# A change to a kernel

A Trainium2 kernel in raw Bass. Each change is traced through the code before it is run; then its result is given, and at the end why.

## The inputs

From the reference program:

~~~python
D_MODEL = 1024
BATCH = 1
SEQ = 1024
DEPTH = 1
D_MIX = D_MODEL
ATT_HEADS = 8
ATT_KV_HEADS = 2
ATT_HEAD_DIM = D_MIX // 16
ATT_WIDTH = ATT_HEADS * ATT_HEAD_DIM
ATT_KV_WIDTH = ATT_KV_HEADS * ATT_HEAD_DIM
WINDOW = 128
MLSTM_HEADS = 4
MLSTM_WIDTH = D_MIX - ATT_WIDTH
MLSTM_HEAD_DIM = MLSTM_WIDTH // MLSTM_HEADS
MLSTM_CHUNK = 64
QK_CONV_WIDTH = 4
IN_COLS = ATT_WIDTH + 2 * ATT_KV_WIDTH + 4 * MLSTM_WIDTH + 2 * MLSTM_HEADS
X_HEADS = 4
X_HEAD_DIM = D_MODEL // X_HEADS
MEM_LEN = 256
D_FF = 2816
FFN_CONV_WIDTH = 3
RMS_EPS = 1e-6
NEG_BIG = -1e30
CHUNK = 64
HEAD_DIM = 64
D_RWKV = 512
D_ATT = 512
D_MIX_2 = D_RWKV + D_ATT
N_RWKV_HEADS = D_RWKV // HEAD_DIM
N_ATT_HEADS = D_ATT // HEAD_DIM
LORA_W = 64
LORA_A = 64
N_LEFT_CHUNKS = 8
BAND = (N_LEFT_CHUNKS + 1) * CHUNK
REL_CLIP = 128
N_REL = CHUNK + REL_CLIP
GN_EPS = 64e-5
D_SHIFT = 4 * D_RWKV + LORA_W + LORA_A
D_IN = D_SHIFT + 4 * D_ATT
_drawn_inputs = setup_inputs
def setup_inputs(seed=0):
    out = dict(first_inputs(seed))
    for name, value in second_inputs(seed + 1).items():
        if name != "x":
            out[name + "_2"] = value
    return out
def setup_inputs(seed=0):
    import zlib
    import numpy as np
    out = dict(_drawn_inputs(seed))
    spreads = {}
    factors = {'norm_mix_g': 6.933,
     'conv_qk_b': 41.621,
     'attn_sinks': 38.528,
     'norm_xattn_g': 8.0,
     'norm_mem_g': 8.0,
     'norm_ffn_g': 3.826,
     'conv_ffn_b': 5.488,
     'norm_final_g': 2.873,
     'b_ada_2': 4.604,
     'w2_2': 5.276,
     'k_k_2': 200.0,
     'k_a_2': 17.404,
     'lnx_g_2': 12.647,
     'lnx_b_2': 64.0,
     'q_norm_g_2': 22.724,
     'k_norm_g_2': 22.964,
     'rel_bias_2': 30.922}
    for name, (base, spread) in spreads.items():
        noise = np.random.default_rng([zlib.crc32(name.encode()), seed]).standard_normal(out[name].shape)
        drawn = base * np.exp(spread * noise) if base else spread * noise
        out[name] = jnp.asarray(drawn.astype(out[name].dtype))
    for name, factor in factors.items():
        out[name] = (out[name] * factor).astype(out[name].dtype)
    return out
~~~

## The kernel

This version passes the check below. Parts that the changes do not touch are left out, as marked.

~~~python
from contextlib import ExitStack
import concourse.bass as bass
from concourse import mybir
F32 = mybir.dt.float32
F32R = mybir.dt.float32r
TOTAL = 52736
ALU = mybir.AluOpType
ACT = mybir.ActivationFunctionType
AX = mybir.AxisListType
MUL, ADD, SUB, MAX, MIN = ALU.mult, ALU.add, ALU.subtract, ALU.max, ALU.min
EH = 0.6065306597126334
SC = 0.25 * 128.0 ** -0.5
NSLOT = 4
# ... lines 14 to 17 left out
    at = 0
# ... lines 19 to 31 left out
W0 = G0 + NSLOT * 2048
WN = sum(PIECES[3:])
class Signals:
    def __init__(self, take):
        self.take, self.sems, self.n, self.value, self.marks, self.strict = take, {}, {}, {}, {}, False
# ... lines 37 to 40 left out
    def on(self, name, *event, by=1):
        self.n[name] = self.n.get(name, 0) + by
        assert self.value.setdefault((name, *event), self.n[name]) == self.n[name], (name, event)
        return self.sem(name), by
    def also(self, name, *event):
        assert self.value.setdefault((name, *event), self.n[name]) == self.n[name], (name, event)
    def at(self, name, *event):
        assert not self.strict or (name, *event) in self.value, (name, event)
        return self.sem(name), self.value.get((name, *event), 1)
    def mark(self, engine, name):
        self.marks[engine, name] = {n: v for n, v in self.n.items() if n.endswith("." + engine)}
    def upto(self, engine, name):
        assert not self.strict or (engine, name) in self.marks, (engine, name)
        return [(self.sem(n), v) for n, v in self.marks.get((engine, name), {}).items()]
    def each(self, events):
        out = []
        for e in events:
            out += self.upto(*e[1:]) if e[0] == "upto" else [self.at(*e)]
        return out
# ... lines 60 to 67 left out
    def __init__(self, eng):
        self.eng, self.seen = eng, {}
    def wait_ge(self, sem, value):
        if self.seen.get(id(sem), 0) < value:
            self.seen[id(sem)] = value
            self.eng.wait_ge(sem, value)
class Places:
    given = []
    def __init__(self, items):
        self.free = [[i, [], 0.0] for i in items]
    def take(self):
        return tuple(self.free.pop(0)[0:2])
    def give(self, item, *events):
        self.free.append([item, list(events), 0.0])
        Places.given.append(self.free[-1])
    def soonest(self, n, never):
        return self.free[n - 1][2] if len(self.free) >= n else never
def v3(ap, k):
    return ap.rearrange("p (k n) -> p k n", k=k)
# ... lines 87 to 100 left out
class Memory:
    def __init__(self, nc, ctx, d):
        self.SB, self.SR, self.d = [], [], d
        for i, n in enumerate(PIECES):
            with nc.sbuf_tensor(f"SB{i}", [128, n], F32) as t:
                self.SB.append(t)
            self.SR.append(ctx.enter_context(nc.sbuf_tensor(f"SR{i}", [128, n], F32R)))
        self.PS = ctx.enter_context(nc.psum_tensor("PS", [128, 4096], F32))
        self.spill = nc.dram_tensor("spill", (1024, 1024), F32, kind="Internal").ap()
        self.spilled = self.spill.rearrange("(k p) n -> p k n", p=128)
        self.asides = nc.dram_tensor("asides", (53 * 128, 512), F32, kind="Internal").ap()
        at = 0
        self.fixed = {}
        for name, n in (("cols", NCOLS), ("rows", NROWS), ("cst", NCST), ("mod", 24), ("gs2", 8), ("small", NSMALL)):
            self.fixed[name] = self.SB[0][:, at:at + n]
            at += n
        assert at == X0
        self.mod, self.gs2, self.small = (self.fixed[n] for n in ("mod", "gs2", "small"))
        self.I = self.cs("I")
        self.XT = v3(self.SB[1][:, :], 8)
        self.first()
        self.second()
# ... lines 123 to 129 left out
    def f32(self, a, n):
        return self.seen(self.SB, a, n)
# ... lines 132 to 135 left out
    def col(self, name, i=0, n=1):
        o = COLS[name][0] + i
        return self.fixed["cols"][:, o:o + n]
    def row(self, name, a=0, b=None):
        o, w = ROWS[name]
        return self.fixed["rows"][:, o + a:o + (w if b is None else b)]
    def cs(self, name, a=0, b=None):
        o, w = CST[name]
        return self.fixed["cst"][:, o + a:o + (w if b is None else b)]
    def pair(self, b):
        return self.PS[:, 1024 * b:1024 * b + 1024]
    def bank(self, b):
        return self.PS[:, 512 * b:512 * b + 512]
    def parts(self, a, b, n=512):
        hi, lo = ([self.f32r(o + k * n, n) for k in range(8)] for o in (a, b))
# ... lines 151 to 161 left out
    def first(self):
        work, f32, small = self.work, self.f32, self.small
        self.xh = [[f32(X0 + 4096 * h + 512 * k, 512) for k in range(8)] for h in range(2)]
        self.xs = [[self.XT[:, k, 512 * h:512 * h + 512] for k in range(8)] for h in range(2)]
# ... lines 166 to 187 left out
        self.memT = [work(28672 + 256 * k, 256) for k in range(8)]
# ... lines 189 to 192 left out
        self.HA0, self.HX = self.parts(W0 + 4096, W0), self.parts(X0, X0 + 4096)
        self.MX = [self.parts(W0 + 18432, W0 + 18432 + 4096), self.parts(W0, W0 + 4096)]
# ... lines 195 to 200 stand in the diff
                                       for g, o in ((self.f32r, 512), (self.f32r, 0), (f32, 0)))
    def second(self):
        work, f32, small = self.work, self.f32, self.small
# ... lines 204 to 220 left out
        self.lo, self.hsq = work(31746, 512), work(32258, 512)
        self.mun = small[:, 512:529]
# ... lines 223 to 235 left out
        hs = lambda h: slice(512 * h, 512 * h + 512)
# ... lines 237 to 239 left out
class Job:
    def __init__(self, name, w, c0, cn, count, src, ready, step, drain, N=512, K=8, cut=8, rows=128, dst=None,
                 view=None, func=ACT.Copy, scale=1.0, wait=(), half=0, base=0):
        self.name, self.w, self.c0, self.cn, self.count, self.src, self.ready = name, w, c0, cn, count, src, ready
        self.step, self.drain, self.N, self.K, self.cut, self.rows, self.dst = step, drain, N, K, cut, rows, dst
        self.view, self.func, self.scale, self.half, self.base = view or (lambda ps: ps), func, scale, half, base
        self.wait = wait if callable(wait) else lambda t: list(wait)
        self.staged, self.aside = {}, dst == "aside"
# ... lines 248 to 257 stand in the diff
        self.dst, self.l2, self.late = dst, l2, list(late)
def normed(tag):
    return lambda k: [("rms.v", "lo", tag, k)]
def tables(m):
# ... lines 262 to 264 left out
    hs = lambda h: slice(512 * h, 512 * h + 512)
    UP = lambda e, name: [("upto", e, name)]
    for h in range(2):
        src, ok = (m.HA0, m.HX)[h], normed(f"mix{h}")
# ... lines 269 to 282 left out
        job(f"out{h}", d["w_out"], 0, 128, 8, m.MX[h], lambda k, h=h: [("mix.v", "lo", h, k)], "add", "gemm.v",
            cut=4, dst=lambda t, h=h: m.xs[h][t], wait=lambda t, h=h: [(f"xr{h}", 0)], half=h)
        job(f"q{h}", d["wq"], 0, 128, 8, m.H2[h], normed(f"x{h}"), "copy", "gemm.a", cut=2,
            dst=lambda t, h=h: m.qx[:, t, hs(h)], wait=UP("pe", "kv0"))
# ... lines 287 to 289 left out
        job(f"ug{h}", d["w_up"], 0, 128, 22, m.HB, normed(f"ffn{h}"), "conv_f", "gemm.a", half=h,
# ... lines 291 to 297 stand in the diff
        for j in range(4):
            for name, c0, step, drain in (("bq", 2176, "copy", "gemm.a"), ("bk", 2688, "copy", "gemm.a"),
                                          ("bg", 3712, "swish", "gemm.v")):
                job(f"{name}{h}{j}", w, c0 + 128 * j, 128, 1, src, ok, step, drain, cut=1, half=h, dst="aside")
        for name, c0, count, dst, base in (("lo", 2048, 1, [[m.lo], [m.lo]], 16), ("r", 0, 4, m.rr, 0), ("k", 512, 4, m.kk, 4),
# ... lines 303 to 305 left out
            else:
                job(f"{name}{h}", w, c0, 128, count, src, ok, "shift", "gemm.a", cut=1 if h else 2, half=h, base=base,
                    wait=([("pre.pe", "kn", 3)] if name in "kv" else UP("pe", "gemm0")) if h else UP("pe", "down1"),
                    dst=lambda t, dst=dst, h=h: dst[h][t])
        job(f"fin{h}", d["w_out2"], 0, 128, 8, m.OP2[h], lambda k, h=h: [("fin.v", "lo", h, k)], "out", "gemm.v",
            cut=8 if h else 2, half=h)
    job("kx", d["wkv"], 0, 128, 8, m.HM, normed("mem"), "copy", "gemm.a", N=256, dst=lambda t: m.kx[:, t, :],
        wait=UP("pe", "kv0"))
    for c in range(2):
        job(f"vx{c}", d["wkv"], 1024 + 512 * c, 512, 2, m.HM, normed("mem"), "copy", "gemm.a",
            dst=lambda t, c=c: m.vx[:, t, 512 * c:512 * c + 512], wait=UP("pe", "kv0"))
# ... lines 317 to 338 stand in the diff
            m.kk[h], lambda j, h=h: [("shift.v", "o", f"k{h}", j)],
            [("hs.pe", "o", "qk13", 1)] if h else UP("pe", "down1"),
            lambda j: m.col("kk", j), m.kn[h], 448, l2=True,
            late=[("seq.v", "yr", 2), ("seq.pe", "out", 2), ("seq.pe", "y", 2, 1)] if h else [])
# ... lines 343 to 348 left out
def chain(*streams):
    rest = []
    for g in streams:
        ended = False
        while not ended:
            steps, ended = advance(g)
            if isinstance(steps, float):
                yield steps
                continue
            rest += steps
            if not ended:
                yield rest
                rest = []
    return rest
# ... lines 363 to 367 left out
        steps = []
# ... lines 369 to 377 left out
        steps, ended = advance(main)
# ... lines 379 to 386 left out
    rest = yield from partly(main, side, n)
    yield rest
    return (yield from side)
def work(step):
# ... lines 391 to 403 left out
        return [("pe", 0.1 + 0.55 * min(5, x[1] + 1) / 5), ("a", 0.2 + 0.6 * min(5, x[1] + 1) / 5)]
# ... lines 405 to 411 stand in the diff
        wide = 1.0 if x[0] else 0.55
# ... lines 413 to 428 left out
    return {
        "av_t": [("pe", 0.7), ("a", 0.6)],
        "slab": [("a", 1.05), ("v", 1.22)], "ev_copy": [("a", 0.6)], "ev_swish": [("a", 0.6), ("v", 0.75)],
# ... lines 432 to 439 stand in the diff
        "pre_x": [("pe", 0.44), ("a", 0.6)], "pre_ar": [("pe", 0.95), ("v", 1.38)], "pre_mm": [("pe", 0.48), ("v", 0.84)],
# ... lines 441 to 448 left out
class Order:
    def __init__(self, m):
        self.m = m
        self.jobs, self.norms, self.heads = tables(m)
        self.steps, self.slabs, self.last = [], [], {}
        self.stage, self.stores, self.tile = Places(range(8)), [], 0
        self.yb, self.pending = {}, []
        self.busy, self.now, self.done = dict.fromkeys(("pe", "v", "a", "g"), 0.0), 0.0, set()
        self.pairs, self.banks = Places([0, 1]), Places([4, 5, 6, 7])
        self.stats = self.conv = 0
        self.wall = None
        self.compose()
    def emit(self, *steps):
        self.steps += steps
# ... lines 463 to 467 left out
    def together(self, main, side, n=1):
        self.run(weave(main, side, n))
    def placed(self, step, ready):
        last = None
        for engine, us in work(step):
# ... lines 473 to 508 left out
    def room(self, *needs):
        while True:
            t = max([p.soonest(n, self.now + 0.5) for p, n in needs], default=0.0)
            if t <= self.now:
                return
            yield t
    def after(self, *names):
        while not self.done.issuperset(names):
            yield self.now + 0.5
    def mark(self, name):
        self.steps.append(("mark", name))
    def slab(self, w, k0, kn, c0, cn, parts=True):
# ... lines 521 to 528 left out
        steps = []
# ... lines 530 to 534 left out
    def drained(self, j, t, b, q):
        self.banks.give(b, (j.drain, "ev", j.name, t))
        if j.aside:
            i, free = self.stage.take()
            j.staged[t] = (self.m.staging[i], free, i)
            if j.name[:2] not in ("bq", "bk"):
                event = {"shift": ("shift.a", "silu") if j.name[0] == "g" else ("shift.v", "o")}.get(j.step, (j.drain, "ev"))
                self.store(i, j, t, *event, j.name, t)
        if j.step in ("conv_m", "conv_f", "shift"):
            self.conv += 1
            if j.step == "conv_m":
                self.pending += [("conv_t", j, t), ("conv_o", j, t)]
            return ("ev_" + j.step, j, t, b, q, self.conv - 1)
        return ("ev_" + j.step, j, t, b, q)
# ... lines 549 to 572 left out
        steps = self.stored(j.aside)
        for k0 in range(0, 8, kn):
# ... lines 575 to 587 left out
    def rms(self, tag, room=lambda *needs: ()):
        n = self.norms[tag]
        yield [("rms_sq", tag)]
        yield [("rms_add", tag, 0)]
        yield [("rms_add", tag, 1), ("rms_add", tag, 2)]
        yield from room((self.banks, 1))
        b, free = self.banks.take()
        self.banks.give(b, ("rms.v", "mean", tag))
# ... lines 596 to 602 stand in the diff
                yield steps
                steps = []
        self.pairs.give(b, ("rms.v", "o", tag, 7))
        self.done.add(tag)
        return steps
    def ada(self):
# ... lines 609 to 627 left out
        b, free = self.pairs.take()
        p, pfree = self.P.take()
        st = self.stat()
# ... lines 631 to 638 left out
        b, free = self.pairs.take()
# ... lines 640 to 644 left out
        b, free = self.banks.take()
# ... lines 646 to 663 left out
        b, free = self.pairs.take()
# ... lines 665 to 670 left out
        b, free = self.banks.take()
# ... lines 672 to 699 left out
    def begun(self):
        j, held = self.jobs["aq0"], []
        p, free = self.pairs.take()
        for t in range(4):
            b, bfree = self.banks.take()
# ... lines 705 to 713 stand in the diff
            yield [("rms_out", "mix0", 2 * t, p), ("rms_out", "mix0", 2 * t + 1, p)]
        self.done.add("normed")
# ... lines 716 to 719 left out
        b, free = self.banks.take()
# ... lines 721 to 732 left out
    def flagged(self, name, *steps):
        self.done.add(name)
        yield list(steps)
# ... lines 736 to 741 left out
        b, free = self.pairs.take()
        p, pfree = self.P.take()
        st = self.stat()
# ... lines 745 to 752 left out
        b, free = self.pairs.take()
# ... lines 754 to 758 left out
        b, free = self.pairs.take()
# ... lines 760 to 781 left out
    def ffn(self, half):
        for t in range(23):
            if t < 22:
                yield from self.gemmT(f"ug{half}", t, 1)
# ... lines 786 to 802 stand in the diff
        b, free = places.take()
# ... lines 804 to 817 left out
        before = f"qk{h}{j - 1}" if j else "qk03" if h else "kk0"
        self.heads[tag] = Scaling(tl, lambda i: [("gemm.a", "ev", got[i].name, 0)],
                                  [("hs.pe", "o", before, 1 if h or j else 3)],
                                  lambda i: m.col(("qng", "kng")[i]), tl, 480, late=[("shift.v", "qng")])
# ... lines 822 to 824 left out
    def norms_qk(self, h):
        for j in range(4):
            yield from self.norm_qk(h, j)
        self.done.add(f"qk{h}")
    def projs(self, h):
        for j in range(4):
            for name in ("bq", "bk", "bg"):
                yield from self.gemmT(f"{name}{h}{j}")
        yield from self.gemmN(f"av{h}2")
# ... lines 834 to 844 left out
        banks = [(2 * got[a * (n > 3)][0] + a * (n < 4), got[a * (n > 3)][1]) for a in range(2)]
        p = [self.P.take() for _ in range(2)]
        st = self.stat()
        for i, (b, free) in enumerate(got):
# ... lines 849 to 887 left out
        b, free = places.take()
# ... lines 889 to 954 left out
        b, free = P8.take()
# ... lines 956 to 972 left out
    def outs(self):
        for cp in range(8):
# ... lines 975 to 981 stand in the diff
            self.split_pairs()
            self.done.add("consts")
            yield from self.after("k0")
        else:
            yield from self.after(("seq", 2), "k1", "qk1")
        yield (yield from self.head_norm(f"kk{half}", self.eight))
        yield from self.after(f"r{half}")
        yield from self.prepare(half, self.eight)
        self.done.add(f"prep{half}")
        if half:
            for i in range(2):
                self.P.give(3 + i, ("hs.pe", "o", "kk1", 3), ("lora.pe", 1, 3), ("prep.v", "9", 1, 3))
                self.PT.give(2 + i, ("hs.pe", "o", "kk1", 3), ("lora.pe", 1, 3), ("upto", "v", "gemm1"))
    def lora_of(self, half):
        if half:
            yield from self.after("lo1", "clear", ("read", 3))
        else:
            yield from self.after("consts", "lo0")
        yield from self.lora(half, self.eight)
# ... lines 1001 to 1025 left out
    def compose(self):
# ... lines 1027 to 1029 left out
        self.busy.update(pe=14.0, v=25.0, a=24.0)
        T, N = self.gemmT, self.gemmN
# ... lines 1032 to 1052 left out
        self.mark("up0")
        self.together(T("down0"), self.rms("ffn1"))
# ... lines 1055 to 1067 stand in the diff
        units = [(j, n) for j in range(4) for n in range(8)]
        self.flow(chain(self.projs(1), T("g1"), T("lo1"), self.clear(), T("r1"), self.after(("read", 3)), T("k1"), T("v1"), self.opens()),
# ... lines 1070 to 1072 left out
        self.banks = self.eight
        for i, free, _ in self.pairs.free:
# ... lines 1075 to 1077 left out
        fin = T("fin0")
# ... lines 1079 to 1082 left out
def tensor_program(pe, w, m, S, o):
    on, at, bank, pair, cs = S.on, S.at, m.bank, m.pair, m.cs
# ... lines 1085 to 1088 left out
        _, k0, kn, _, cn, _ = o.slabs[q]
        out = bank(b)[0:j.rows, 0:j.N]
        whi, wlo = m.slot_hi(q % NSLOT, kn, cn), m.slot_lo(q % NSLOT, kn, cn)
        hi, lo = j.src[0:2]
# ... lines 1093 to 1104 left out
    def mmN(j, got, q, ka, kb):
        _, k0, kn, _, cn, _ = o.slabs[q]
        whi, wlo = m.slot_hi(q % NSLOT, kn, cn), m.slot_lo(q % NSLOT, kn, cn)
        w.wait_ge(*at("split.v", q))
        for t, (b, free) in enumerate(got):
# ... lines 1110 to 1114 left out
            for k in range(ka, kb):
                hi, lo = j.src[0][k][:, sl], j.src[1][k][:, sl]
                for e in S.each(j.ready(k)):
                    w.wait_ge(*e)
                pe.matmul(out, hi, whi[:, k - k0, :], start=(k == 0), stop=False)
# ... lines 1120 to 1132 stand in the diff
        w.wait_ge(*at("ada.a", "c"))
# ... lines 1134 to 1153 left out
    def win_s(n, jp, b, free, p, pfree, st):
        W = 256 if n else 128
# ... lines 1156 to 1208 left out
        for q, (src, ready) in enumerate(((c1, ("gates.v", "c1")), (iR, ("gates.a", "ws")), (fR, ("gates.a", "em")))):
# ... lines 1210 to 1296 left out
    def cross_o(n, b, free, q):
# ... lines 1298 to 1303 left out
        for t in range(8):
            for kt in range(2):
                c = (t // 2 * 2 + kt) * 128
                i = pe.matmul(pair(b)[:, t * 128:(t + 1) * 128], m.vx[:, kt, t * 128:(t + 1) * 128],
# ... lines 1308 to 1320 stand in the diff
        n = 2 * len(s.src)
# ... lines 1322 to 1335 left out
    def band_s(j, n, banks, p, st):
        W = 128 * min(5, n + 1)
        k0 = (n + 1) * 128 - W
        q_, k_ = m.atts[j % 2]
        w.wait_ge(*at(f"bl{j % 2}", j))
        for _, free in banks:
# ... lines 1342 to 1386 left out
        half = cp // 4
# ... lines 1388 to 1502 left out
    def seq_out(cp, b, free):
        w.wait_ge(*at("seq.g", "y", cp))
        for e in S.each(free):
            w.wait_ge(*e)
# ... lines 1507 to 1513 stand in the diff
              pre_ar=pre_ar, pre_mm=pre_mm, pre_kn=pre_kn, pre_v=pre_v, pre_up=pre_up, pre_add=pre_add, pre_turn=pre_turn,
# ... lines 1515 to 1519 left out
def vector_program(v, w, m, S, o):
    on, at, bank, pair, small = S.on, S.at, m.bank, m.pair, m.small
    split = [0]
# ... lines 1523 to 1534 left out
        hi, lo, _, to, _ = m.RAW
        def low(i):
            w.wait_ge(*at("raw.a", "hi", i))
            v.tensor_tensor(lo[i], to[i], hi[i].bitcast(F32), SUB).then_inc(*on("raw.v", "lo", i))
        w.wait_ge(*at("cols", 0))
        w.wait_ge(*at(f"xp{k // 2}", 0))
        v.tensor_scalar(to[k], m.xh[0][k], m.col("g_mix", k), None, MUL).then_inc(*on("raw.v", "g", k))
# ... lines 1542 to 1600 left out
        v.tensor_tensor(m.glo[t], g, m.ghi[t].bitcast(F32), SUB).then_inc(*on("ffn.v", "lo", j.half, t))
# ... lines 1602 to 1627 left out
    def rms_add(tag, i):
        n = o.norms[tag]
        part = lambda k, c: n.squares[:, k * n.T:(k + c) * n.T]
        if i < 2:
            w.wait_ge(*at("rms.a", "sq", tag, 4 * i + 3))
            v.tensor_tensor(part(4 * i, 2), part(4 * i, 2), part(4 * i + 2, 2), ADD).then_inc(*on("rms.v", "add", tag, i))
        else:
            w.wait_ge(*at("rms.v", "add", tag, 1))
# ... lines 1636 to 1653 stand in the diff
        def low(i):
# ... lines 1655 to 1668 stand in the diff
        if n:
            w.wait_ge(*at("ada.pe", "t", n - 1))
        v.tensor_copy(m.arow, bank(b)[:, 0:64]).then_inc(*on("ada.v", "row", n))
    def ada_t(n, b, free):
        ps, t = half(n % 2), n // 2 * 4
        w.wait_ge(*at("ada.pe", "t", n))
        w.wait_ge(*at("cols", 0))
        v.tensor_tensor(m.mod[ps, t:t + 4], bank(b)[ps, 0:4], m.col("b_ada", t, 4)[ps, :], ADD).then_inc(*on("ada.v", "mod", n))
# ... lines 1677 to 1686 left out
        bias = v3(m.alib[:, 1024 * jp:1024 * jp + 1024], 4)[:, :, 256 - W:256]
# ... lines 1688 to 1809 left out
        hi, lo = m.MX[h][0:2]
        w.wait_ge(*at("mix.a", "hi", h, k))
        v.tensor_tensor(lo[k], m.mixs[k][:, 512 * h:512 * h + 512], hi[k].bitcast(F32), SUB).then_inc(*on("mix.v", "lo", h, k))
# ... lines 1813 to 1833 left out
        v.tensor_tensor(crossed(1, n), h8(pair(b)), crossed(0, n).bitcast(F32), SUB).then_inc(*on("cross.v", "lo", n))
# ... lines 1835 to 1837 left out
        st = small[:, s.at:s.at + n]
# ... lines 1839 to 1844 left out
            v.tensor_scalar(st, bank(b)[:, 0:n], 1.0 / 64, 1e-6, MUL, ADD).then_inc(*on("hs.v", "mean", tag))
# ... lines 1846 to 1862 left out
    def band_s(j, n, banks, p, st):
        W = 128 * min(5, n + 1)
# ... lines 1865 to 1960 left out
    def pre_kn(cp, got):
        KN = m.per[cp % 2]["KN"]
# ... lines 1963 to 1969 left out
        both = lambda x: x.unsqueeze(1).unsqueeze(1).to_broadcast([128, 2, 4, 64])
# ... lines 1971 to 1990 left out
            v.tensor_tensor(T, h4(bank(got[a][0])[:, 0:256]), T, ADD).then_inc(*on("pre.v", "T", cp, l, a))
# ... lines 1992 to 2023 left out
        y, st = m.ych[cp % 2], small[:, 672 + 16 * (cp % 2):688 + 16 * (cp % 2)]
# ... lines 2025 to 2038 left out
        st = small[:, 672 + 16 * (cp % 2):688 + 16 * (cp % 2)]
# ... lines 2040 to 2044 left out
        y, st = m.ych[cp % 2], small[:, 672 + 16 * (cp % 2):688 + 16 * (cp % 2)]
# ... lines 2046 to 2054 left out
    def fin_part(h, k, mark):
        hi, lo = m.OP2[h]
        w.wait_ge(*at("fin.a", "hi", h, k))
# ... lines 2058 to 2064 stand in the diff
              band_y=band_y, mun=mun, prep_a=prep_a, prep_b=prep_b, prep_bon=prep_bon, pre_ar=pre_ar,
              pre_mm=pre_mm, pre_kn=pre_kn, pre_i=pre_i, pre_t0=pre_t0, pre_up=pre_up, pre_turn=pre_turn, pre_add=pre_add, seq_0=seq_0, seq_x=seq_x, seq_z=seq_z,
# ... lines 2067 to 2070 left out
def scalar_program(a, w, m, S, o):
    on, at, bank, pair, small = S.on, S.at, m.bank, m.pair, m.small
    split = [0]
# ... lines 2074 to 2090 left out
        src = j.view(bank(b)[0:j.rows, 0:j.cn if j.cn != 128 else j.N])
        a.activation(j.dst(t), src, j.func, scale=j.scale).then_inc(*on("gemm.a", "ev", j.name, t))
# ... lines 2093 to 2096 left out
        a.activation(j.dst(t), bank(b), ACT.Tanh, scale=0.5).then_inc(*on("gemm.a", "tanh", j.name, t))
# ... lines 2098 to 2103 left out
        hi, n = m.RAW[0], o.norms["mix0"]
# ... lines 2105 to 2119 left out
        a.activation(m.tmp, j.dst(t), ACT.Tanh, scale=0.5).then_inc(*on("conv.a", "tanh", j.name, t))
# ... lines 2121 to 2130 left out
    def ev_shift(j, t, b, q, c):
# ... lines 2132 to 2135 left out
        if j.name[0] == "g":
            w.wait_ge(*at("shift.v", "o", j.name, t))
            a.activation(j.dst(t), j.dst(t), ACT.Silu).then_inc(*on("shift.a", "silu", j.name, t))
# ... lines 2139 to 2142 left out
    def rms_sq(tag):
        n = o.norms[tag]
        for e in S.each(n.free):
            w.wait_ge(*e)
# ... lines 2147 to 2166 stand in the diff
            i = a.activation(m.c32[k], m.col("c", k).to_broadcast([128, 32]), ACT.Silu)
        i.then_inc(*on("ada.a", "c"))
    def stats(st, G):
        return [small[:, 128 + 32 * st + k * G:128 + 32 * st + (k + 1) * G] for k in range(4)]
    def av_t(h, b, free):
        w.wait_ge(*at("win.pe", "av", h))
        a.activation(m.avt[:, 4 * h:4 * h + 4, :], v3(bank(b), 4), ACT.Copy).then_inc(*on("win.a", "av", h))
    def win_x(n, jp, p, st):
        W = 256 if n else 128
# ... lines 2176 to 2248 left out
    def cross_t(n, b, free, p, q, qfree):
# ... lines 2250 to 2252 left out
        a.activation(m.PTv2[q][:, 0:512], pair(b)[:, 0:512], ACT.Copy).then_inc(*on("cross.a", "pt", n))
    def cross_o(n, b, free, q):
        hi = v3(m.f32r(W0 + (0 if n // 4 else 8192), 4096), 8)[:, :, 128 * (n % 4):128 * (n % 4) + 128]
# ... lines 2256 to 2258 left out
        a.activation(hi, h8(pair(b)), ACT.Copy).then_inc(*on("cross.a", "hi", n))
# ... lines 2260 to 2268 stand in the diff
        st = small[:, s.at:s.at + n]
        if s.l2:
            w.wait_ge(*at("hs.pe", "sum", tag, len(s.src) - 1))
            a.activation(st, bank(b)[:, 0:n], ACT.Sqrt).then_inc(*on("hs.a", "root", tag))
        else:
            w.wait_ge(*at("hs.v", "mean", tag))
            a.activation(st, st, ACT.Sqrt).then_inc(*on("hs.a", "root", tag))
# ... lines 2276 to 2281 left out
    def band_t(j, n, a_, b, free, p, q, qfree):
        W = 128 * min(5, n + 1)
# ... lines 2284 to 2338 left out
    def seq_var(cp):
        st = small[:, 672 + 16 * (cp % 2):688 + 16 * (cp % 2)]
        w.wait_ge(*at("seq.v", "v2", cp))
        a.activation(st[:, 8:16], st[:, 8:16], ACT.Sqrt).then_inc(*on("seq.a", "root", cp))
    def fin_part(h, k, mark):
        for e in ("pe", "v", "a"):
            for x in S.upto(e, mark):
                w.wait_ge(*x)
# ... lines 2347 to 2353 stand in the diff
              seq_u=seq_u, seq_sq=seq_sq, seq_var=seq_var, fin_part=fin_part)
# ... lines 2355 to 2357 left out
def gpsimd_program(g, w, m, S, o):
    on, at = S.on, S.at
    def load():
        g.memset(m.mva[:, :, :, 128:129], 1.0).then_inc(*on("ones.g", 0))
# ... lines 2362 to 2624 left out
~~~

## The check

Each version is built for the chip and then run in the instruction-level simulator with its race detector on. The run must end, and the outputs must be finite and agree with the reference within bounds. A version can fail by a data race, a semaphore race, a deadlock, NaN or inf, wrong values, a read of memory that it has not written, or a refusal by the build. The simulator fills memory that was never written with NaN and refuses most reads of bytes that still belong to an earlier tile.

## Change 1, to the kernel above

~~~diff
--- before.py
+++ after.py
@@ -195,6 +195,7 @@
         self.HB, self.HA = self.parts(W0 + 8192, W0 + 8192 + 4096), self.parts(W0, W0 + 4096)
         self.HM = self.parts(W0 + 30720, W0 + 28672, 256)
         self.H2 = [self.HB, self.HA]
+        self.lows = [f32(W0 + 12288, 4096), f32(W0 + 4096, 4096)]
         self.pads_f = [work(6144, 514), work(6658, 514)]
         place = [W0 + (16384 + 1024 * m if m < 16 else 1024 * (m - 16)) for m in range(22)]
         self.ghi, self.glo, self.gf = ([g(a + o, 512) for a in place]
@@ -248,10 +249,12 @@
         if self.aside:
             self.dst, self.wait = (lambda t: self.staged[t][0]), (lambda t: self.staged[t][1])
 class Norm:
-    def __init__(self, src, ready, gain, parts, free=(), T=512, bias=None, to=None, extra=()):
-        self.src, self.ready, self.gain, self.hi, self.lo, self.sq = src, ready, gain, parts[0], parts[1], parts[2]
-        self.to, self.squares = to or parts[3], parts[4]
-        self.split, self.free, self.T, self.bias, self.extra = to is None, list(free), T, bias, list(extra)
+    def __init__(self, src, ready, gain, parts, st, free=(), T=512, squares=None, before=None):
+        self.src, self.ready, self.gain, self.st, self.T, self.before = src, ready, gain, st, T, before
+        self.hi, self.lo, self.sq, self.to, self.squares = parts
+        self.free = list(free)
+        if squares:
+            self.sq, self.squares = squares
 class Scaling:
     def __init__(self, src, ready, free, col, dst, at, l2=False, late=()):
         self.src, self.ready, self.free, self.col, self.at = src, ready, list(free), col, at
@@ -291,7 +294,7 @@
             dst=lambda t: m.gf[t], wait=UP("pe", "down0" if h else "o1"))
         job(f"uu{h}", d["w_up"], 2816, 128, 22, m.HB, normed(f"ffn{h}"), "up", "gemm.v", half=h)
         job(f"down{h}", d["w_down"], 0, 128, 8, (m.ghi, m.glo), lambda k, h=h: [("ffn.v", "lo", h, k)], "add",
-            "gemm.v", K=22, dst=lambda t, h=h: m.xs[h][t], half=h,
+            "gemm.v", K=22, dst=lambda t, h=h: m.xs[h][t], half=h, cut=4,
             wait=lambda t, h=h: [("gemm.v", "ev", f"o{h}", t)])
         w, src, ok = d["w_in2"], m.H2[h], normed(f"n2{h}")
         job(f"av{h}2", w, 3200, 512, 4, src, ok, "copy", "gemm.a", half=h, dst="aside")
@@ -317,22 +320,22 @@
     col = lambda name: lambda k: m.col(name, k)
     mldone = [("upto", e, "ml") for e in ("pe", "v", "a")]
     added = lambda name: lambda k: [("gemm.v", "ev", name, k)]
+    st = lambda i, n=4: m.small[:, i:i + n]
     norms = {
-        "mix0": Norm(m.xh[0], lambda k: [(f"xp{k // 2}", 0)], col("g_mix"), m.HA0),
-        "mix1": Norm(m.xh[1], lambda k: [("xh1", 0)], col("g_mix"), m.HX, UP("v", "mix0")),
-        "mem": Norm(m.memT, lambda k: [("mem", 0)], col("g_mem"), m.HM, mldone, T=256),
-        "x0": Norm(m.xs[0], added("out0"), col("g_x"), m.HB,
+        "mix0": Norm(m.xh[0], lambda k: [(f"xp{k // 2}", 0)], col("g_mix"), m.HA0, st(265)),
+        "mix1": Norm(m.xh[1], lambda k: [("xh1", 0)], col("g_mix"), m.HX, st(269), UP("v", "mix0")),
+        "mem": Norm(m.memT, lambda k: [("mem", 0)], col("g_mem"), m.HM, st(273, 2), mldone, T=256),
+        "x0": Norm(m.xs[0], added("out0"), col("g_x"), m.HB, st(277),
                    [*mldone, ("upto", "a", "parts"), ("upto", "v", "parts")]),
-        "x1": Norm(m.xs[1], added("out1"), col("g_x"), m.HA, UP("pe", "kv0")),
-        "ffn0": Norm(m.xs[0], added("o0"), col("g_ffn"), m.HB, UP("pe", "o0")),
-        "ffn1": Norm(m.xs[1], added("o1"), col("g_ffn"), m.HB, UP("pe", "up0")),
+        "x1": Norm(m.xs[1], added("out1"), col("g_x"), m.HA, st(281), UP("pe", "kv0")),
+        "ffn0": Norm(m.xs[0], added("o0"), col("g_ffn"), m.HB, st(265), UP("pe", "o0")),
+        "ffn1": Norm(m.xs[1], added("o1"), col("g_ffn"), m.HB, st(269), UP("pe", "up0")),
     }
     for h in range(2):
-        free = UP("pe", ("up1", "down1")[h])
-        norms[f"fin{h}"] = Norm(m.xs[h], added(f"down{h}"), col("g_fin"), m.H2[h], free, to=m.xs[h])
-        norms[f"n2{h}"] = Norm(m.xs[h], lambda k, h=h: [("rms.v", "o", f"fin{h}", k)],
-                               lambda k: m.gs2[:, k:k + 1], m.H2[h], [*free, ("upto", "v", f"fin{h}")],
-                               bias=lambda k: m.mod[:, k:k + 1], extra=[("ada.v", "gs2")])
+        free, a = UP("pe", ("up1", "down1")[h]), (W0 + 12288, W0)[h]
+        norms[f"fin{h}"] = Norm(m.xs[h], added(f"down{h}"), col("g_fin"), m.H2[h], st((265, 529)[h], 8), free)
+        norms[f"n2{h}"] = Norm(m.xs[h], added(f"down{h}"), lambda k: m.gs2[:, k:k + 1], m.H2[h], None, free,
+                               squares=(m.H2[h][3], m.lows[h]), before=col("g_fin"))
     heads = {}
     for h in range(2):
         heads[f"kk{h}"] = Scaling(
@@ -405,7 +408,7 @@
     if name == "band_o":
         return [("pe", 0.1 + 1.1 * min(5, x[1] + 1) / 5)]
     if name == "rms_out":
-        return [("v", 1.45), ("a", 1.3)] if x[0][:3] != "fin" else [("v", 0.7)]
+        return [("v", 1.45), ("a", 0.65)]
     if name == "ev_shift":
         return [("a", 0.6), ("v", 1.45)] + ([("a", 0.65)] if x[0].name[0] == "g" else [])
     if name in ("win_s", "win_x", "win_p", "win_t", "win_o"):
@@ -432,8 +435,9 @@
         "ada_mm": [("pe", 1.0), ("v", 0.2)], "ada_t": [("pe", 0.1), ("v", 0.1)], "ev_gate": [("v", 0.7)], "ev_scaled": [("v", 0.75), ("a", 0.3)], "ev_conv_m": [("a", 0.6), ("v", 2.9)],
         "conv_t": [("a", 0.65)], "conv_o": [("v", 0.7)],
         "ev_add": [("v", 0.7)], "ev_out": [("v", 0.75)], "rms_sq": [("a", 5.0)], "rms_add": [("v", 1.25)],
-        "rms_sum": [("pe", 0.9), ("v", 0.7), ("a", 1.9)],
-        "rms_rcp": [("v", 3.4)], "hs_sq": [("a", 0.65)],
+        "rms_sum": [("pe", 0.5), ("v", 0.2), ("a", 1.5), ("v", 0.9)],
+        "rms_row": [("pe", 0.9)], "last_sum": [("pe", 0.9), ("v", 1.0), ("a", 1.5), ("v", 1.5)], "last_row": [("pe", 1.8)],
+        "last_out": [("v", 2.3), ("a", 0.65)], "hs_sq": [("a", 0.65)],
         "hs_sum": [("pe", 0.9)], "hs_fin": [("v", 0.2), ("a", 1.5), ("v", 0.2)], "hs_t": [("pe", 0.45), ("v", 0.7)],
         "hs_o": [("pe", 0.86), ("v", 0.75)], "lora_t": [("a", 1.9)], "lora": [("pe", 0.9), ("a", 0.75), ("a", 0.75)],
         "prep_a": [("v", 3.9), ("a", 1.9)], "prep_m": [("pe", 0.9)], "prep_b": [("v", 1.6)], "prep_g": [("g", 3.2)], "prep_bon": [("v", 0.2)],
@@ -596,7 +600,7 @@
         yield [("rms_sum", tag, b, free)]
         yield from room((self.pairs, 1))
         b, free = self.pairs.take()
-        steps = [("rms_rcp", tag, b, free)]
+        steps = [("rms_row", tag, b, free)]
         for k in range(8):
             steps.append(("rms_out", tag, k, b))
             if k % 2 and k < 7:
@@ -705,9 +709,13 @@
             q = self.slab(j.w, 0, 8, j.c0 + 128 * t, 128)
             self.tile += 1
             held.append((j, t, b, q))
-            yield [("slab", q), ("mm", j, b, bfree, q, 0, 8), *([("rms_sum", "mix0", 2 * p, free)] if t == 1 else [])]
-        self.pairs.give(p, ("rms.v", "o", "mix0", 7))
-        yield [("rms_rcp", "mix0", p, []), *[self.drained(*x) for x in held], ("ada_c",), ("load_x1",)]
+            yield [("slab", q), ("mm", j, b, bfree, q, 0, 8)]
+            if t == 1:
+                yield [("rms_sum", "mix0", 2 * p, free)]
+            if t == 2:
+                self.pairs.give(p, ("rms.v", "o", "mix0", 7))
+                yield [("rms_row", "mix0", p, []), *[self.drained(*x) for x in held]]
+        yield [self.drained(*held[3]), ("ada_c",), ("load_x1",)]
         yield from self.gemmT("ak0")
         for t in range(4):
             yield from self.gemmT("mo0", t, 1)
@@ -786,17 +794,33 @@
             if t:
                 yield from self.gemmT(f"uu{half}", t - 1, 1)
     def last_norms(self, h):
-        rest = yield from self.rms(f"fin{h}")
-        again = self.rms(f"n2{h}")
-        yield [*rest, ("mark", f"fin{h}"), *next(again)]
-        return (yield from again)
+        yield from self.after(f"down{h}")
+        both = (f"fin{h}", f"n2{h}")
+        for tag in both:
+            yield [("rms_sq", tag)]
+        for i in range(2):
+            yield [("rms_add", tag, i) for tag in both]
+        yield [("rms_add", tag, 2) for tag in both]
+        yield from self.room((self.banks, 1))
+        b, free = self.banks.take()
+        self.banks.give(b, ("rms.v", "mean", both[1]))
+        yield [("last_sum", h, b, free)]
+        yield from self.room((self.pairs, 1))
+        b, free = self.pairs.take()
+        yield [("last_row", h, b, free)]
+        for k in range(8):
+            if k == 7:
+                self.pairs.give(b, ("rms.v", "o", both[1], 7))
+            yield [("last_out", h, k, b)]
+        self.done.update(both)
     def head_norm(self, tag, places):
         s = self.heads[tag]
         n = len(s.src)
         yield from self.room((places, 1))
         b, bfree = places.take()
+        yield [("hs_sq", tag, j) for j in range(n if s.l2 else 1)]
         for j in range(n):
-            yield [("hs_sq", tag, j), ("hs_sum", tag, j, b, bfree)]
+            yield [("hs_sum", tag, j, b, bfree), *[("hs_sq", tag, j + 1)] * (j < n - 1 and not s.l2)]
         places.give(b, ("hs.v", "mean", tag) if not s.l2 else ("hs.a", "root", tag))
         yield [("hs_fin", tag, b)]
         yield from self.room((places, 1))
@@ -975,7 +999,7 @@
             yield from self.puts_out(cp)
     def rotated(self, half):
         if not half:
-            yield (yield from self.last_norms(1))
+            yield from self.last_norms(1)
             yield [("spill", 1), ("mark", "spill"), ("consts",)]
             for i in range(8):
                 self.stage.give(i, ("spill", 1), ("upto", "a", "spill"), ("upto", "v", "spill"))
@@ -1055,13 +1079,11 @@
         self.mark("down0")
         self.run(self.ffn(1))
         self.mark("up1")
-        self.together(T("down1"), self.last_norms(0), 1.5)
-        self.mark("down1")
-        self.emit(("spill", 0), ("mun",))
         self.conv = 0
         self.stage = Places([])
-        self.flow(chain(T("lo0"), T("k0"), T("r0"), T("v0"), T("g0"), self.projs(0)),
-                  self.rotated(0), self.lora_of(0), chain(self.after("kk0"), self.norms_qk(0)))
+        self.flow(chain(T("down1"), self.flagged("end1", ("mark", "down1"), ("mun",)), self.after("n20"), T("lo0"), T("k0"), T("r0"),
+                        T("v0"), T("g0"), self.projs(0)),
+                  chain(self.last_norms(0), self.flagged("spill0", ("spill", 0))), self.rotated(0), self.lora_of(0), chain(self.after("kk0"), self.norms_qk(0)))
         self.mark("gemm0")
         self.done.add("gemm0")
         self.pairs, self.P, self.PT = Places([]), Places([]), Places([])
@@ -1120,13 +1142,35 @@
                 pe.matmul(out, hi, wlo[:, k - k0, :], start=False, stop=False)
                 i = pe.matmul(out, lo, whi[:, k - k0, :], start=False, stop=(k == 7))
         i.then_inc(*on("gemm.pe", q))
-    def rms_sum(tag, b, free):
+    def sums(tag, out):
         n = o.norms[tag]
         w.wait_ge(*at("cst", 0))
-        for e in S.each(free):
-            w.wait_ge(*e)
         w.wait_ge(*at("rms.v", "add", tag, 2))
-        pe.matmul(bank(b)[:, 0:n.T], cs("ones"), n.sq[0], start=True, stop=True).then_inc(*on("rms.pe", "sum", tag))
+        for t in range(n.T // 128):
+            i = pe.matmul(out[:, t:t + 1], n.sq[0][:, 128 * t:128 * t + 128], cs("ones")[:, 0:1], start=True, stop=True)
+        i.then_inc(*on("rms.pe", "sum", tag))
+    def rms_sum(tag, b, free):
+        for e in S.each(free):
+            w.wait_ge(*e)
+        sums(tag, bank(b))
+    def rms_row(tag, b, free):
+        n = o.norms[tag]
+        w.wait_ge(*at("rms.v", "diag", tag))
+        for e in S.each(free):
+            w.wait_ge(*e)
+        pe.matmul(pair(b)[:, 0:n.T], cs("ones"), n.sq[1], start=True, stop=True).then_inc(*on("rms.pe", "row", tag))
+    def last_sum(h, b, free):
+        for e in S.each(free):
+            w.wait_ge(*e)
+        for i, tag in enumerate((f"fin{h}", f"n2{h}")):
+            sums(tag, bank(b)[:, 4 * i:4 * i + 4])
+    def last_row(h, b, free):
+        for e in S.each(free):
+            w.wait_ge(*e)
+        for i, tag in enumerate((f"fin{h}", f"n2{h}")):
+            w.wait_ge(*at("rms.v", "diag", tag))
+            pe.matmul(pair(b)[:, 512 * i:512 * i + 512], cs("ones"), o.norms[tag].sq[1], start=True, stop=True).then_inc(
+                *on("rms.pe", "row", tag))
     def ada_mm(n, b, free, q):
         view = m.slot_raw(q % NSLOT, 8, 256)
         w.wait_ge(*at(f"slot{q % NSLOT}", q))
@@ -1308,13 +1352,14 @@
                               m.PTv2[q][:, c:c + 128], start=(kt == 0), stop=(kt == 1))
         i.then_inc(*on("cross.pe", "o", n))
     def hs_sum(tag, j, b, free):
-        n = len(o.heads[tag].src)
+        s = o.heads[tag]
+        n, sq = len(s.src), s.dst[j] if s.l2 else m.hsq
         w.wait_ge(*at("hs.a", "sq", tag, j))
         for e in S.each(free):
             w.wait_ge(*e)
         for t in range(4):
             c = t * 2 * n + 2 * j
-            i = pe.matmul(bank(b)[:, c:c + 2], m.hsq[:, t * 128:(t + 1) * 128], cs("bo"), start=True, stop=True)
+            i = pe.matmul(bank(b)[:, c:c + 2], sq[:, t * 128:(t + 1) * 128], cs("bo"), start=True, stop=True)
         i.then_inc(*on("hs.pe", "sum", tag, j))
     def hs_t(tag, b, free):
         s = o.heads[tag]
@@ -1507,7 +1552,8 @@
         for j in range(4):
             x = transpose(bank(b)[:, 128 * j:128 * j + 128], m.ych[cp % 2][:, 128 * j:128 * j + 128])
         x.then_inc(*on("seq.pe", "out", cp))
-    do = dict(mark=lambda name: S.mark("pe", name), mm=mm, mmN=mmN, rms_sum=rms_sum, ada_mm=ada_mm, ada_t=ada_t, av_t=av_t, win_s=win_s,
+    do = dict(mark=lambda name: S.mark("pe", name), mm=mm, mmN=mmN, rms_sum=rms_sum, rms_row=rms_row, last_sum=last_sum,
+              last_row=last_row, ada_mm=ada_mm, ada_t=ada_t, av_t=av_t, win_s=win_s,
               win_t=win_t, win_o=win_o, gates_f=gates_f, gates_t=gates_t, ml_e=ml_e, ml_q=ml_q, ml_s=ml_s, ml_k=ml_k,
               ml_c=ml_c, ml_o=ml_o, cross_s=cross_s, cross_t=cross_t, cross_o=cross_o, hs_sum=hs_sum, hs_t=hs_t,
               hs_o=hs_o, band_s=band_s, band_t=band_t, band_o=band_o, lora=lora, prep_m=prep_m, pre_x=pre_x,
@@ -1636,18 +1682,21 @@
             v.tensor_tensor(part(0, 2), part(0, 2), part(4, 2), ADD).then_inc(*on("rms.v", "add4", tag))
             w.wait_ge(*at("rms.v", "add4", tag))
             v.tensor_tensor(part(0, 1), part(0, 1), part(1, 1), ADD).then_inc(*on("rms.v", "add", tag, 2))
+    def diagonal(n, x):
+        t = n.T // 128
+        return v.tensor_tensor(v3(n.sq[1][:, 0:n.T], t), m.I.unsqueeze(1).to_broadcast([128, t, 128]),
+                               x.unsqueeze(2).to_broadcast([128, t, 128]), MUL)
     def rms_sum(tag, b, free):
         n = o.norms[tag]
         w.wait_ge(*at("rms.pe", "sum", tag))
-        v.tensor_scalar(n.sq[0], bank(b)[:, 0:n.T], 1.0 / 1024, 1e-6, MUL, ADD).then_inc(*on("rms.v", "mean", tag))
-    def rms_rcp(tag, b, free):
-        n = o.norms[tag]
+        v.tensor_scalar(n.st, bank(b)[:, 0:n.T // 128], 1.0 / 1024, 1e-6, MUL, ADD).then_inc(*on("rms.v", "mean", tag))
         w.wait_ge(*at("rms.a", "root", tag))
-        for e in S.each(free):
-            w.wait_ge(*e)
-        v.reciprocal(pair(b)[:, 0:n.T], n.sq[0]).then_inc(*on("rms.v", "inv", tag))
+        v.reciprocal(n.st, n.st).then_inc(*on("rms.v", "inv", tag))
+        w.wait_ge(*at("rms.v", "inv", tag))
+        diagonal(n, n.st).then_inc(*on("rms.v", "diag", tag))
+    def rms_row(tag, b, free):
         if tag == "mix0":
-            w.wait_ge(*at("rms.v", "inv", tag))
+            w.wait_ge(*at("rms.pe", "row", tag))
             v.tensor_copy(m.tmp, pair(b)[:, 0:512]).then_inc(*on("raw.v", "inv"))
     def rms_out(tag, k, b):
         n = o.norms[tag]
@@ -1655,14 +1704,51 @@
             w.wait_ge(*at("rms.a", "hi", tag, i))
             v.tensor_tensor(n.lo[i], n.to[i], n.hi[i].bitcast(F32), SUB).then_inc(*on("rms.v", "lo", tag, i))
         w.wait_ge(*at("cols", 0))
-        w.wait_ge(*at("rms.v", "inv", tag))
-        for e in S.each([*n.free, *n.extra]):
+        w.wait_ge(*at("rms.pe", "row", tag))
+        for e in S.each(n.free):
             w.wait_ge(*e)
         v.scalar_tensor_tensor(out=n.to[k], in0=n.src[k], scalar=n.gain(k), in1=pair(b)[:, 0:n.T], op0=MUL,
                                op1=MUL).then_inc(*on("rms.v", "o", tag, k))
-        if n.split and k:
+        if k:
             low(k - 1)
-        if n.split and k == 7:
+        if k == 7:
+            low(7)
+    def last_sum(h, b, free):
+        f, n = o.norms[f"fin{h}"], o.norms[f"n2{h}"]
+        q, q2 = f.st[:, 0:4], f.st[:, 4:8]
+        w.wait_ge(*at("rms.pe", "sum", f"n2{h}"))
+        v.tensor_scalar(q, bank(b)[:, 0:4], 1.0 / 1024, 1e-6, MUL, ADD).then_inc(*on("rms.v", "mean", f"fin{h}"))
+        w.wait_ge(*at("rms.v", "mean", f"fin{h}"))
+        v.reciprocal(q, q).then_inc(*on("rms.v", "inv", f"fin{h}"))
+        w.wait_ge(*at("rms.v", "inv", f"fin{h}"))
+        v.scalar_tensor_tensor(out=q2, in0=bank(b)[:, 4:8], scalar=1.0 / 1024, in1=q, op0=MUL, op1=MUL).then_inc(
+            *on("rms.v", "mean", f"n2{h}"))
+        w.wait_ge(*at("rms.v", "mean", f"n2{h}"))
+        v.tensor_scalar(q2, q2, 1e-6, None, ADD).then_inc(*on("rms.v", "eps", h))
+        w.wait_ge(*at("rms.v", "eps", h))
+        v.reciprocal(q2, q2).then_inc(*on("rms.v", "inv", f"n2{h}"))
+        w.wait_ge(*at("rms.a", "root", f"fin{h}"))
+        diagonal(f, q).then_inc(*on("rms.v", "diag", f"fin{h}"))
+        diagonal(n, q2).then_inc(*on("rms.v", "diag", f"n2{h}"))
+    def last_out(h, k, b):
+        f, n = o.norms[f"fin{h}"], o.norms[f"n2{h}"]
+        def low(i):
+            w.wait_ge(*at("rms.a", "hi", f"n2{h}", i))
+            v.scalar_tensor_tensor(out=n.lo[i], in0=n.to[i], scalar=m.mod[:, i:i + 1], in1=n.hi[i].bitcast(F32), op0=ADD,
+                                   op1=SUB).then_inc(*on("rms.v", "lo", f"n2{h}", i))
+        w.wait_ge(*at("cols", 0))
+        w.wait_ge(*at("ada.v", "gs2"))
+        w.wait_ge(*at("rms.pe", "row", f"n2{h}"))
+        for e in S.each(n.free):
+            w.wait_ge(*e)
+        v.scalar_tensor_tensor(out=f.src[k], in0=f.src[k], scalar=f.gain(k), in1=pair(b)[:, 0:512], op0=MUL, op1=MUL).then_inc(
+            *on("rms.v", "o", f"fin{h}", k))
+        w.wait_ge(*at("rms.v", "o", f"fin{h}", k))
+        v.scalar_tensor_tensor(out=n.to[k], in0=f.src[k], scalar=n.gain(k), in1=pair(b)[:, 512:1024], op0=MUL,
+                               op1=MUL).then_inc(*on("rms.v", "o", f"n2{h}", k))
+        if k:
+            low(k - 1)
+        if k == 7:
             low(7)
     def ada_mm(n, b, free, q):
         w.wait_ge(*at("gemm.pe", q))
@@ -2058,7 +2144,8 @@
         v.tensor_tensor(lo[k], m.src2[h][k], hi[k].bitcast(F32), SUB).then_inc(*on("fin.v", "lo", h, k))
     do = dict(mark=lambda name: S.mark("v", name), slab=slab, raw=raw, ev_scaled=ev_scaled, ev_gate=ev_gate, ev_add=ev_add, ev_swish=ev_swish,
               ev_conv_m=ev_conv_m, conv_o=conv_o, ev_conv_f=ev_conv_f, ev_up=ev_up, ev_shift=ev_shift, ev_out=ev_out, rms_add=rms_add,
-              rms_sum=rms_sum, rms_rcp=rms_rcp, rms_out=rms_out, ada_mm=ada_mm, ada_t=ada_t, ada_end=ada_end, win_s=win_s, win_t=win_t,
+              rms_sum=rms_sum, rms_row=rms_row, rms_out=rms_out, last_sum=last_sum, last_out=last_out,
+              ada_mm=ada_mm, ada_t=ada_t, ada_end=ada_end, win_s=win_s, win_t=win_t,
               gates_log=gates_log, gates_scan=gates_scan, gates_max=gates_max, gates_exp=gates_exp, gates_t=gates_t,
               ml_e=ml_e, ml_q=ml_q, ml_s=ml_s, ml_c=ml_c, ml_h=ml_h, ml_o=ml_o, win_p=win_p, mix_part=mix_part, cross_s=cross_s, cross_p=cross_p,
               cross_t=cross_t, cross_o=cross_o, hs_fin=hs_fin, hs_t=hs_t, hs_o=hs_o, band_s=band_s,
@@ -2147,20 +2234,25 @@
         for k in range(8):
             for e in S.each(n.ready(k)):
                 w.wait_ge(*e)
-            a.activation(n.sq[k], n.src[k], ACT.Square).then_inc(*on("rms.a", "sq", tag, k))
+            a.activation(n.sq[k], n.src[k], ACT.Square, scale=n.before(k) if n.before else 1.0).then_inc(
+                *on("rms.a", "sq", tag, k))
     def rms_sum(tag, b, free):
         n = o.norms[tag]
         w.wait_ge(*at("rms.v", "mean", tag))
-        a.activation(n.sq[0], n.sq[0], ACT.Sqrt).then_inc(*on("rms.a", "root", tag))
+        a.activation(n.st, n.st, ACT.Sqrt).then_inc(*on("rms.a", "root", tag))
     def rms_out(tag, k, b):
         n = o.norms[tag]
-        if n.bias:
-            w.wait_ge(*at("rms.v", "o", tag, k))
-            a.activation(n.to[k], n.to[k], ACT.Identity, bias=n.bias(k)).then_inc(*on("rms.a", "bias", tag, k))
-            w.wait_ge(*at("rms.a", "bias", tag, k))
-        if n.split:
-            w.wait_ge(*at("rms.v", "o", tag, k))
-            a.activation(n.hi[k], n.to[k], ACT.Copy).then_inc(*on("rms.a", "hi", tag, k))
+        w.wait_ge(*at("rms.v", "o", tag, k))
+        a.activation(n.hi[k], n.to[k], ACT.Copy).then_inc(*on("rms.a", "hi", tag, k))
+    def last_sum(h, b, free):
+        st = o.norms[f"fin{h}"].st
+        w.wait_ge(*at("rms.v", "inv", f"n2{h}"))
+        a.activation(st, st, ACT.Sqrt).then_inc(*on("rms.a", "root", f"fin{h}"))
+    def last_out(h, k, b):
+        n = o.norms[f"n2{h}"]
+        w.wait_ge(*at("rms.v", "o", f"n2{h}", k))
+        w.wait_ge(*at("ada.v", "gs2"))
+        a.activation(n.hi[k], n.to[k], ACT.Identity, bias=m.mod[:, k:k + 1]).then_inc(*on("rms.a", "hi", f"n2{h}", k))
     def ada_c():
         w.wait_ge(*at("cols", 0))
         for k in range(8):
@@ -2260,9 +2352,9 @@
     def hs_sq(tag, j):
         s = o.heads[tag]
         w.wait_ge(*at("cols", 0))
-        for e in S.each([*s.ready(j), *([("hs.pe", "sum", tag, j - 1)] if j else s.free)]):
-            w.wait_ge(*e)
-        a.activation(m.hsq, s.src[j], ACT.Square, scale=s.col(j) if s.l2 else 1.0).then_inc(*on("hs.a", "sq", tag, j))
+        for e in S.each([*s.ready(j), *([*s.free, *s.late] if s.l2 else [("hs.pe", "sum", tag, j - 1)] if j else s.free)]):
+            w.wait_ge(*e)
+        a.activation(s.dst[j] if s.l2 else m.hsq, s.src[j], ACT.Square, scale=s.col(j) if s.l2 else 1.0).then_inc(*on("hs.a", "sq", tag, j))
     def hs_fin(tag, b):
         s = o.heads[tag]
         n = 8 * len(s.src)
@@ -2347,7 +2439,7 @@
         a.activation(m.OP2[h][0][k], m.src2[h][k], ACT.Copy).then_inc(*on("fin.a", "hi", h, k))
     do = dict(mark=lambda name: S.mark("a", name), load=load, slab=slab, raw=raw, ev_scaled=ev_scaled, ev_copy=ev_copy, ev_swish=ev_swish,
               ev_conv_m=ev_conv_m, conv_t=conv_t, ev_conv_f=ev_conv_f, ev_up=ev_up, ev_shift=ev_shift, ev_out=ev_out, rms_sq=rms_sq,
-              rms_sum=rms_sum, rms_out=rms_out, ada_c=ada_c, av_t=av_t, win_x=win_x, win_t=win_t, win_o=win_o, gates_f=gates_f,
+              rms_sum=rms_sum, rms_out=rms_out, last_sum=last_sum, last_out=last_out, ada_c=ada_c, av_t=av_t, win_x=win_x, win_t=win_t, win_o=win_o, gates_f=gates_f,
               gates_log=gates_log, gates_exp=gates_exp, ml_x=ml_x, ml_k=ml_k, ml_c=ml_c, mix_part=mix_part,
               cross_x=cross_x, cross_t=cross_t, cross_o=cross_o, hs_sq=hs_sq, hs_fin=hs_fin, band_x=band_x,
               band_t=band_t, lora_t=lora_t, lora=lora, prep_a=prep_a, pre_x=pre_x, pre_v=pre_v,
~~~

### Trace

1. The hunks in order.
- `m.lows`: two fp32 views, at W0+12288 and W0+4096.
- `Norm`: gains `st`, `squares`, `before`; loses `bias`, `to`, `extra`.
- `down{h}`: `cut=4`.
- Norm table: `st` slices of `small` at 265, 269, 273, 277, 281, 529; `n2{h}` is now ready on `added(f"down{h}")` and squares into `H2[h][3]`/`lows[h]`.
- Cost tables: these only steer the order.
- `rms`, `begun`: `rms_rcp` becomes `rms_row`; in `begun`, `rms_row` and three drains move to t == 2.
- `last_norms`: rewritten; one bank, one pair; `last_sum`, `last_row`, `last_out`.
- `head_norm`, `hs_sq`, `hs_sum`: l2 squares go to `s.dst[j]`.
- `compose`: `down1`, `last_norms(0)`, `spill 0` and `rotated(0)` in one flow.
- PE: `sums` (N=1 matmuls), `rms_row`, `last_sum`, `last_row`.
- Vector: `diagonal`, new `rms_sum`, `last_sum`, `last_out`.
- Scalar: `Square` with scale, `Sqrt` on `st`, `last_sum`, `last_out`.

2. Ordinary norm, T=512. `sums` writes columns 0..3 of `bank(b)`, each `sq[0][:,128t:..].T @ ones[:,0:1]`, the per-token sums. Each has `start=True`; nothing accumulates, so cleared bits cost nothing (the Trainium skill, "PSUM — Partial Sum Buffer": `first_mm` clears bits, not data). The chain is mean (waits `rms.pe sum`), Sqrt (waits `mean`), reciprocal (waits `root`), `w.wait_ge(*at("rms.v","inv",tag))`, then `diagonal`. Every link carries a wait.

3. `diagonal` writes `sq[1][p,t,j] = I[p,j]*st[p,t]`; `ones.T @ sq[1]` gives column 128t+j = `st[j,t]` on all partitions, which is correct. For `mem`, t=2 and `st(273,2)` fit. `sq[1]` was last read by `rms_add` 2, which precedes through add2, pe sum, mean. `rms_out` overwrites the region only after `rms.pe row`. Whether `n.sq[k]` is an fp32 or F32R view is in left-out lines 151 to 161. The old code used the same operand names, `cs("ones")` and `n.sq[0]`, with `sq[0]` as the moving operand; as stationary operand its type is not printed.

4. `small` ranges: 265..268, 269..272, 273..274, 277..280, 281..284; fin0 takes 265..272, fin1 takes 529..536. `mun` is 512..528, so 529 is adjacent, not overlapping; `stats` ends at 128+32·st. Other users of 265..284 and 529..536 are in left-out lines. fin0 reuses ffn0/ffn1 slices, whose last reader `diagonal` precedes down0/up1, and `rms_sq fin0` waits on `pe up1`.

5. `begun`. With p=0, `rms_sum` uses bank 0 = `pair(0)[:,0:512]`. `rms_row` overwrites it after `rms.v diag`, which follows the mean that read the bank. At t=2 three drains are issued, `held[3]` after the loop; all four banks return once.

6. Regions of the last norms. HB = parts(W0+8192, W0+12288); HA = parts(W0, W0+4096). `lows[0]` is HB's low part, `lows[1]` HA's low part. The helper `a = (W0+12288, W0)[h]` is unused. HA0 = parts(W0+4096, W0) shows that argument order matters. If `parts[3]` (`to`) aliases the low part and `parts[2]`/`parts[4]` the high part, fin squares fill the high part and n2 squares the low part, consistent with `lows`. Lines 151 to 161 decide this and are left out.

7. Arithmetic of `last_sum`. q = mean(x²)+eps, then q = 1/q = r². q2 = (S2/1024)·r², where S2 sums (g_fin·x)², so q2 = mean(y²); plus eps; reciprocal; scalar `Sqrt` over all eight columns gives r and r2. `last_out`: y = x·g·r into `xs`, then to = y·gs2·r2, hi = to+mod, lo = (to+mod)−hi. This matches the old two norms.

8. Waits inside vector `last_sum`. `rms.pe sum n2` comes after fin's sums, since matmuls complete in program order (the Trainium skill, "TensorE: Matmul & The Clock Gate"). Each of mean, inv, mean n2, eps is waited on. Scalar Sqrt waits `inv n2`, both diagonals follow `root fin`. The bank is given on `mean n2`, the last reader of it.

9. `last_row` writes both banks of the pair, each after its `diag`; `last_out` waits `row n2`, the later one. `last_out` writes `xs[k]` in place: were scalar squares done? `row n2` follows add2 of both tags, which follows `sq 3` and `sq 7` waits of both; closed. `low(i)` writes `lo[i]` after `hi` i. `hi[1]` and `to[1]` overwrite the diagonals only after `row n2`. The pair is given on `o n2 7`, its last read.

10. Does `rms_sq n2` have its inputs? It waits `added(down h)` and `free`; `col("g_fin")` was loaded long before, and scalar waited `cols` in `ada_c`. In `rms_add`, add 2 waits `add 1` only, as before; with interleaving the order fin0, n20, fin1, n21 keeps `add 0` behind a lower count on the same semaphore.

11. Schedule. `last_norms(h)` starts with `after("down{h}")`. Nothing printed adds that name to `done`; `gemmT` is left out, though `after("k0")`, `after("r{half}")` and `after("lo0")` show that job names are added somewhere. `after("n20")` is met by `self.done.update(both)`. Marks: `up1` is set before the flow. For h=1, `free = UP("pe","down1")` is taken from the mark emitted by `flagged("end1",...)`; `rotated(0)` wakes on `down1`, possibly before that mark is emitted. `upto` reads marks from an earlier pass, so the wait exists anyway. On PE, `last_sum(1)` lies at least five yields later; the mark follows `T("down1")` directly in `chain`, which joins the rest steps to the next yield. No cycle is shown.

12. Overlap of `down1` with `last_norms(0)`. HB spans W0+8192..W0+16384; `place` is W0+16384.. for m<16 and W0..W0+6144 for m=16..21. Disjoint from HB. HA overlaps `place`, covered by `pe down1`. `lo0` and others wait `UP("pe","down1")` and follow `end1` in the chain. `mun` is now emitted possibly before `last_out 0`; its waits are left out.

13. l2 heads. `hs_sq` writes `kn[h][j]` after `ready`, `free` and `late`. `hs_sum` reads it after `hs.a sq`; later writes of `dst` follow `hs_fin`, which waits `sum` of the last j. For kk1, `late` needs seq 2 events, and `rotated(1)` waits `after(("seq",2),...)` before issuing, so scalar does not block on unissued work provided that flag covers `out 2` and `yr 2`. For kk0, does `kn[0]` have earlier readers? `free` is `pe down1`, which formerly guarded `hsq`; `late` is empty, and the address of `kn[0]` is left out. `kk0` follows `last_norms(1)` and `consts` in its stream. The l2 heads no longer use `hsq`: `qk00` waits `hs.pe o kk0`, while `qk` heads chain among themselves; the first write of `hsq` at work 32258 now leans on that wait, which follows `down1`. Non-l2 order sq0, sum0, sq1, sum1 is unchanged.

14. `spill 0` follows `last_norms(0)`; its waits are left out. If it named `rms.v o fin0 7`, that event still exists; the mark `fin{h}` is gone, and under `strict` a use of `upto v fin{h}` would assert. The printed use was removed.

15. Weighing. No printed line yields a certain fault. The unknowns are the N=1 matmul's operand type, the layout in `parts`, the spill waits and the `small` users. The riskiest new access is the in-place write of `xs[k]` and `n.to[k]` in `last_out`, closed by `w.wait_ge(*at("rms.pe","row",f"n2{h}"))`. The forecast is a pass, with a data race as the likeliest alternative.

Verdict before the run: it passes the check (chance of passing: 62 in 100).

### Result

The version passed the check. It also gave the right result on a Trainium2 chip.

## Why change 1 passed

A near version failed with a data race:

~~~text
PsumBankConflict: PSUM bank conflict (core 0): DVE READ(PS) and the earlier PE WRITE(PS) both use PSUM bank 4, partitions 0-31, and nothing orders them: the earlier instruction is PE instruction #6559 and engine DVE is only synchronized with PE instructions through #6555.
Prior Instruction I-7395 :  PE Matmult out=[dt.float32@PS_set+2055:[[4096, 128], [1, 1]]] in=[dt.float32@SB0_set+1410:[[3536, 128], [1, 1]], dt.float32@SB3_set+12672:[[16384, 128], [1, 128]]] start_tensor_calc=True stop_tensor_calc=True tile_size=(128, 128) tile_position=(0, 0)  update:S[rms_pe]++1
[cut]
~~~

From that version to this one:

~~~diff
--- before.py
+++ after.py
@@ -1717,10 +1717,9 @@
         f, n = o.norms[f"fin{h}"], o.norms[f"n2{h}"]
         q, q2 = f.st[:, 0:4], f.st[:, 4:8]
-        w.wait_ge(*at("rms.pe", "sum", f"fin{h}"))
+        w.wait_ge(*at("rms.pe", "sum", f"n2{h}"))
         v.tensor_scalar(q, bank(b)[:, 0:4], 1.0 / 1024, 1e-6, MUL, ADD).then_inc(*on("rms.v", "mean", f"fin{h}"))
         w.wait_ge(*at("rms.v", "mean", f"fin{h}"))
         v.reciprocal(q, q).then_inc(*on("rms.v", "inv", f"fin{h}"))
         w.wait_ge(*at("rms.v", "inv", f"fin{h}"))
-        w.wait_ge(*at("rms.pe", "sum", f"n2{h}"))
         v.scalar_tensor_tensor(out=q2, in0=bank(b)[:, 4:8], scalar=1.0 / 1024, in1=q, op0=MUL, op1=MUL).then_inc(
             *on("rms.v", "mean", f"n2{h}"))
~~~

The tightest spot is the one PSUM bank shared by both sums. On TensorE, `last_sum` calls `sums(tag, bank(b)[:, 4 * i:4 * i + 4])` twice: fin fills columns 0 to 3, n2 columns 4 to 7, four matmuls each. VectorE's first read, `bank(b)[:, 0:4]`, needs only fin's data, but it must also stay out of the bank while n2's matmuls write.

The rule comes from the Trainium skill, "PSUM — Partial Sum Buffer": two engines on one bank and quadrant collide even at different columns. The message agrees.

The line that keeps it right is `w.wait_ge(*at("rms.pe", "sum", f"n2{h}"))` ahead of the first read. Matmuls complete in program order, so all eight are done.

The near version waited there on `f"fin{h}"` and placed the n2 wait two instructions later. Its message fits: VectorE is synchronized through #6555, the write is #6559, four later. I-7395 writes `PS_set+2055` = 4·512 + 7, bank 4, column 7, n2's last matmul, the one with `S[rms_pe]++1`. Its operand `SB3_set+12672` = 12288 + 3·128 is likely n2's `n.sq[0]` at t = 3, which is `m.H2[0][3][0]`, lying at the start of `m.lows[0]`. The VectorE read is not named; it is likely the `tensor_scalar` on `bank(b)[:, 0:4]`. The near version on a chip: not run.

The trace in hindsight. Step 8 found the deciding wait but justified it only as making fin's sums ready; it never raised the bank collision between the read of columns 0 to 3 and n2's writes. Step 15 named the in-place write in `last_out` as riskiest instead.

Step 4 is false in "`stats` ends at 128+32·st": it starts there and ends at 128+32·st+4·G.

Steps 3, 4, 6, 11, 12, 13 and 14 rested on left-out lines. The pass settles their doubts for this run: the N=1 matmul builds (float32 operands in the message), and the `parts` layout, `small` slices, `kn[0]` and spill waits raised no fault.

To carry over. When a change packs two TensorE results into different columns of one PSUM bank and quadrant, check that the first VectorE or ScalarE read of that bank waits for the last matmul into the bank, or that the later matmuls wait for that read; a wait only for the columns it reads is not enough.
